# A change to a kernel

A Trainium2 kernel in Tile. Each change is traced through the code before it is run; then its result is given, and at the end why.

## The inputs

From the reference program:

~~~python
D_MODEL = 1024
BATCH = 1
SEQ = 2048
DEPTH = 1
HG_HEADS = 8
HG_DK = 128
HG_DV = D_MODEL // HG_HEADS
HG_CHUNK = 64
RET_HEADS = 8
RET_DV = D_MODEL // RET_HEADS
RET_DK = RET_DV // 2
RET_CHUNK = 128
ROPE_BASE = 10000.0
EPS = 1e-6
HG_Q = HG_HEADS * HG_DK
HG_V = HG_HEADS * HG_DV
RET_Q = RET_HEADS * RET_DK
RET_V = RET_HEADS * RET_DV
SPLITS = [HG_Q, HG_Q, HG_V, HG_V, RET_Q, RET_Q, RET_V, RET_V, D_MODEL, D_MODEL]
D_IN = sum(SPLITS)
kernel_name = "hybrid_hgrn2_retention_gated_block"
_drawn_inputs = setup_inputs
def setup_inputs(seed: int = 0) -> dict:
    key = jax.random.key(seed)
    ks = jax.random.split(key, 12)
    f32 = jnp.float32
    x = jax.random.normal(ks[0], (BATCH, SEQ, D_MODEL), f32)
    c = jax.random.normal(ks[1], (BATCH, D_MODEL), f32)
    norm_g = 1.0 + 0.05 * jax.random.normal(ks[2], (DEPTH, D_MODEL), f32)
    w_ada = 0.5 * D_MODEL ** -0.5 * jax.random.normal(ks[3], (DEPTH, D_MODEL, 3 * D_MODEL), f32)
    b_ada = 0.02 * jax.random.normal(ks[4], (DEPTH, 3 * D_MODEL), f32)
    w_in = D_MODEL ** -0.5 * jax.random.normal(ks[5], (DEPTH, D_MODEL, D_IN), f32)
    hg_lb_logits = 0.5 * jax.random.normal(ks[6], (DEPTH + 1, HG_Q), f32)
    hg_norm_g = 1.0 + 0.05 * jax.random.normal(ks[7], (DEPTH, HG_V), f32)
    ret_norm_g = 1.0 + 0.05 * jax.random.normal(ks[8], (DEPTH, RET_V), f32)
    w_out = D_MODEL ** -0.5 * jax.random.normal(ks[9], (DEPTH, D_MODEL, D_MODEL), f32)
    final_g = 1.0 + 0.05 * jax.random.normal(ks[10], (D_MODEL,), f32)
    return {"x": x, "c": c, "norm_g": norm_g, "w_ada": w_ada, "b_ada": b_ada,
            "w_in": w_in, "hg_lb_logits": hg_lb_logits, "hg_norm_g": hg_norm_g,
            "ret_norm_g": ret_norm_g, "w_out": w_out, "final_g": final_g}
def setup_inputs(seed=0):
    import zlib
    import numpy as np
    out = dict(_drawn_inputs(seed))
    spreads = {}
    factors = {'norm_g': 4.096, 'b_ada': 3.833, 'hg_lb_logits': 8.0, 'hg_norm_g': 8.0, 'ret_norm_g': 8.0}
    for name, (base, spread) in spreads.items():
        noise = np.random.default_rng([zlib.crc32(name.encode()), seed]).standard_normal(out[name].shape)
        drawn = base * np.exp(spread * noise) if base else spread * noise
        out[name] = __import__('jax').numpy.asarray(drawn.astype(out[name].dtype))
    for name, factor in factors.items():
        out[name] = (out[name] * factor).astype(out[name].dtype)
    return out
~~~

## The kernel

This version passes the check below. Parts that the changes do not touch are left out, as marked.

~~~python
from contextlib import ExitStack, contextmanager
from itertools import chain
import concourse.bass as bass
import concourse.tile as tile
from concourse import mybir
from concourse.masks import make_identity
from concourse._compat import with_exitstack
F32 = mybir.dt.float32
F32R = mybir.dt.float32r
I32 = mybir.dt.int32
U8 = mybir.dt.uint8
AF = mybir.ActivationFunctionType
ALU = mybir.AluOpType
AX = mybir.AxisListType
PSUM = bass.MemoryType.PSUM
DRAM = bass.MemoryType.DRAM
EPS = 1e-6
D = 1024
L = 2048
P = 128
KT = D // P
H = 8
NP = H // 2
SB = 1024
NSB = L // SB
BLK = 512
NBLK = SB // BLK
CH = SB // P
NA = 28
# ... lines 30 to 57 stand in the diff
    nc = tc.nc
    V, S, G = nc.vector, nc.scalar, nc.gpsimd
    class InOrder:
        def matmul(self, **kw):
            return tc.keep_in_program_order(nc.tensor.matmul(**kw))
        def transpose(self, **kw):
            return tc.keep_in_program_order(nc.tensor.transpose(**kw))
    PE = InOrder()
    cpool = ctx.enter_context(tc.tile_pool(name="cpool", bufs=1))
    apool = ctx.enter_context(tc.tile_pool(name="apool", bufs=1))
    wpool = ctx.enter_context(tc.tile_pool(name="wpool", bufs=1))
    upool = ctx.enter_context(tc.tile_pool(name="upool", bufs=1))
    dpool = ctx.enter_context(tc.tile_pool(name="dpool", bufs=1, space=DRAM))
    pp = ctx.enter_context(tc.tile_pool(name="pp", bufs=1, space=PSUM))
    small = {"o": 2, "lv": 1, "x0": 1, "x1": 1, "v": 1}
    def bank(name, tag):
        return pp.tile([P, 512], F32, name=name, tag=tag, bufs=small[tag])
    def tmp(name, cols=512):
        return upool.tile([P, cols], F32, name=name, tag="tp", bufs=NTP)
    def dram(name, shape):
        return dpool.tile(shape, F32, name=name, tag=name)
    def const(name, shape, src, dt=F32):
# ... lines 80 to 83 left out
    def const_(name, shape, src, dt=F32):
# ... lines 85 to 87 left out
    NC = 4 * NBLK
# ... lines 89 to 96 left out
        G.tensor_copy(out=dmsk, in_=m32[:, 64:66].unsqueeze(1).broadcast_to([P, NC, 2]))
        for t, src in lates:
            nc.sync.dma_start(out=t, in_=src)
        V.tensor_scalar(out=epsx, in0=epsx, scalar1=float(P), scalar2=None, op0=ALU.mult)
        V.tensor_scalar(out=gnt, in0=gnt, scalar1=float(P) ** 0.5, scalar2=None, op0=ALU.mult)
    ident = cpool.tile([P, P], F32, name="ident", tag="ident")
# ... lines 103 to 108 left out
    xrows = []
    xwhere = [("f", 1)] + [("k", 2)] * 2 + [("q", 2)] * 2 + [("A", NA)] * 3
    for t in range(8):
        tag, bufs = xwhere[t]
        n = {"f": 2 * 513, "k": 1025, "q": 1024, "A": 1024}[tag]
        pool = apool if tag == "A" else upool
        xrows.append(pool.tile([P, n], F32, name=f"xrow{t}", tag=tag, bufs=bufs)[:, 0:1024])
# ... lines 116 to 118 left out
        load_rows(t)
    ng = const("ng", [P, KT], a["ng_t"])
    bad = const("bad", [P, 2 * KT], a["bada_t"])
# ... lines 122 to 127 stand in the diff
    V.tensor_scalar(out=bad[:, KT : 2 * KT], in0=bad[:, KT : 2 * KT], scalar1=1.0, scalar2=None, op0=ALU.add)
    def lower_bounds():
        lbt = tmp("lbt", 4 * H)
        V.tensor_tensor(out=lbt[:, 0:H], in0=lg[:, 0:H], in1=lg[:, H : 2 * H], op=ALU.max)
        V.tensor_tensor(out=lbt[:, H : 2 * H], in0=lg[:, 0:H], in1=lbt[:, 0:H], op=ALU.subtract)
        V.tensor_tensor(out=lbt[:, 2 * H : 3 * H], in0=lg[:, H : 2 * H], in1=lbt[:, 0:H], op=ALU.subtract)
        S.activation(out=lbt[:, H : 3 * H], in_=lbt[:, H : 3 * H], func=AF.Exp)
        V.tensor_tensor(out=lbt[:, 3 * H : 4 * H], in0=lbt[:, H : 2 * H], in1=lbt[:, 2 * H : 3 * H], op=ALU.add)
# ... lines 136 to 141 stand in the diff
            G.tensor_scalar(out=ss, in0=ss, scalar1=n * EPS, scalar2=None, op0=ALU.add)
        else:
            G.tensor_tensor(out=ss, in0=ss, in1=eps, op=ALU.add)
        G.tensor_tensor(out=dst, in0=ss, in1=mhalf.broadcast_to([P, w]), op=ALU.pow)
    epsx = const_("epsx", [P, H], a["epsx"])
# ... lines 147 to 156 stand in the diff
            self.lanes = []
            self.side = []
            self.late = []
# ... lines 160 to 180 left out
        def post(self, wait, fn):
            self.posts.append((self.now + wait, fn))
        def deliver(self, all_=False):
            some = False
            for x in list(self.posts):
                if all_ or x[0] <= self.now:
                    self.posts.remove(x)
                    x[1]()
                    some = True
            return some
# ... lines 191 to 221 left out
    bg = Background()
    held = {}
    def take(tag, cap):
        n = 0
        while held.get(tag, 0) >= cap:
            bg.force()
            n += 1
            if n > 400:
                raise RuntimeError(f"no {tag} is freed")
        if n:
            print("forced", tag, n)
        held[tag] = held.get(tag, 0) + 1
    def give(tag, n=1):
        held[tag] -= n
    combos = {}
    CNAMES = ("A11", "A12", "A22", "S1", "S3", "S2", "S4")
    def halves(t):
        return t[:, 0, :], t[:, 1, :]
    def a_tile(name):
        return halves(apool.tile([P, 2, 512], F32R, name=name, tag="A", bufs=NA))
    def split_into(t, src):
# ... lines 243 to 251 stand in the diff
        use("S3", h21)
        V.tensor_tensor(out=h11, in0=h22, in1=h11, op=ALU.subtract)
        use("S2", h11)
        V.tensor_tensor(out=h12, in0=h12, in1=h11, op=ALU.add)
        use("S4", h12)
    def resident(sb, j):
        def use(nm, src):
# ... lines 259 to 264 stand in the diff
        made = []
        for i in range(2):
            w = apool.tile([P, 1024], F32, name=f"wa{kt}_{i}", tag="A", bufs=NA)
# ... lines 268 to 270 left out
    def row_of_c():
        scb = apool.tile([P, 1024], F32, name="scb", tag="A", bufs=NA)
# ... lines 273 to 284 left out
    def ada(kt, ws, scb):
        m = mods[:, 2 * kt : 2 * kt + 2]
        for i in range(2):
            w = ws[i]
            V.tensor_tensor_reduce(
                out=w, in0=w, in1=scb, scale=1.0, scalar=bad[:, i * KT + kt : i * KT + kt + 1], op0=ALU.mult, op1=ALU.add,
                accum_out=m[:, i : i + 1],
            )
        V.scalar_tensor_tensor(
            out=m[:, 1:2], in0=m[:, 1:2], scalar=float(D) ** 0.5, in1=ng[:, kt : kt + 1], op0=ALU.mult, op1=ALU.mult
        )
        modp[kt], amul[kt] = m[:, 0:1], m[:, 1:2]
    def wsrc(q, b):
        kind, n = QUADS[q][1:]
        k, side = 2 * (b // 2), b % 2
        src, col = {
            "a": (lambda: a["w_a"][n // 2], 2 * (n % 2) + side),
            "v": (lambda: a["w_c"][n // 2], n % 2 + 2 * side),
            "b": (lambda: a["w_b"][n], side),
            "A": (lambda: a["w_d"][n], 2 * side),
            "B": (lambda: a["w_d"][n], 1 + 2 * side),
        }[kind]
# ... lines 307 to 313 stand in the diff
            self.parts = {}
# ... lines 315 to 330 stand in the diff
                nc.scalar.dma_start(out=as_src(t), in_=wsrc(q, {11: 0, 12: 2}.get(b, b)))
                self.nload += 1
        def have(self, q, b):
            while (q, b) not in self.raw:
                if not self.free:
                    raise RuntimeError(f"no weight tile for {QUADS[q]} {b}")
                self.load(0)
            return self.raw[q, b]
        def drop(self, q, b):
            del self.raw[q, b]
            self.free += 1
        def add(self, out, x, y):
            V.tensor_tensor(out=out, in0=x, in1=y, op=ALU.add)
        def split(self, t):
# ... lines 345 to 360 stand in the diff
                    y = [z.rearrange("p (k two h d) -> p two k h d", k=4, h=2, two=2) for z in t]
                    for two in range(2):
                        split_into([z[:, two] for z in y], x[:, two])
# ... lines 364 to 378 stand in the diff
        def pump(self, upto):
            while self.nsplit < min(upto, len(seq)):
                m, q = seq[self.nsplit]
                self.split(halves(wpool.tile([P, 2, 512], F32R, name=f"b{m}_{q}", tag="bw", bufs=NBW)))
    PRIO = 400
    W = Weights()
    ACOMBO = {1: "A11", 2: "A12", 3: "S4", 4: "A22", 5: "S1", 6: "S2", 7: "S3"}
    xb, yb, vb = {}, {}, {}
    def product_step(ps, m, q, j, first, last):
        sb = QUADS[q][0]
        at = combos[sb, ACOMBO[m], j]
        bt = W.parts[m, q]
        at_j = j % 2 * 2 + j // 2
        ls = [z[:, at_j * P : (at_j + 1) * P] for z in bt]
        for n, (x, y) in enumerate(((0, 0), (0, 1), (1, 0))):
            PE.matmul(
                out=ps, lhsT=ls[x], rhs=at[y], start=first and n == 0, stop=last and n == 2,
                skip_group_check=True,
            )
# ... lines 398 to 400 left out
        t = upool.tile([P, 512], F32, name=nm, tag="cc", bufs=NCC)
        S.activation(out=t, in_=ps, func=AF.Copy)
# ... lines 403 to 429 left out
    def xtag(q):
        return f"x{q % 2}"
# ... lines 432 to 449 left out
    hdone, rdone, vsent, rsent, usent, gsent, hfin = {}, {}, {}, {}, {}, {}, {}
    us = {}
    vd = {(h, sb): dram(f"vd{h}_{sb}", [SB, P]) for h in range(H) for sb in range(NSB)}
# ... lines 453 to 464 stand in the diff
            take_a(sb, n, ch, tb, z)
        elif kind == "v":
            take_v(sb, n, ch, tb, z)
        elif kind == "b":
            take_b(sb, n, ch, tb, z)
        else:
            take_g(sb, n, "AB".index(kind), ch, tb, z)
    def take_a(sb, h, ch, tb, z):
# ... lines 473 to 480 left out
            fkq[h, sb] = (f, k, q)
        f, k, q = fkq[h, sb]
# ... lines 483 to 493 stand in the diff
        if (ch, tb) == (0, 1):
            bg.lanes.append(tree(h, sb, f, k, q))
            bg.lanes.append(hgrn_out(h, sb))
    def take_v(sb, h, s, tb, z):
        y = tmp(f"vt{s}_{h}_{sb}_{tb}")
        V.transpose(out=y, in_=z)
        dst = (vdr[h // 2, sb][h % 2] if s else vd[h, sb])[tb * BLK : (tb + 1) * BLK, :]
        def store():
            for i in range(4):
                nc.sync.dma_start(
                    out=dst[:, 32 * i : 32 * i + 32].rearrange("(b a) j -> a b j", a=32),
# ... lines 505 to 511 stand in the diff
    def tables():
        for i, nm in enumerate(("cos", "sin")):
            x, y = tmp(f"tab{i}"), tmp(f"tabt{i}")
# ... lines 515 to 526 left out
    def load_rot(q, tb):
        b = QUADS[q][0] * NBLK + tb
        ct, sn = tmp(f"ct{q}_{tb}"), tmp(f"sn{q}_{tb}")
        sl = slice(b * BLK, (b + 1) * BLK)
        nc.sync.dma_start(out=ct, in_=lin[0, :, sl].unsqueeze(0).broadcast_to([4, 32, BLK]))
        for two in range(2):
            nc.sync.dma_start(
                out=sn[64 * two : 64 * two + 64, :], in_=lin[1 + two, :, sl].unsqueeze(0).broadcast_to([2, 32, BLK])
            )
        rots[tb] = ct, sn
    def take_b(sb, p, s, tb, z):
        b = sb * NBLK + tb
        nm = f"{s}_{p}_{b}"
        ct, sn = rots[tb]
        sw = tmp(f"sw{nm}")
        r = tmp(f"ro{nm}") if (s, tb) == (0, 1) else z
        V.tensor_tensor(out=sw[64:128, :], in0=z[0:64, :], in1=sn[0:64, :], op=ALU.mult)
# ... lines 544 to 566 stand in the diff
        n = 0
        while usent.get((s, h, b), bg.now) > bg.now - 5.0:
            bg.force()
            n += 1
            if n > 400:
# ... lines 572 to 582 stand in the diff
        nm = f"{s}_{h}_{b}"
        if ch == 0:
            sg = tmp(f"sz{nm}")
# ... lines 586 to 593 left out
        else:
            S.activation(out=z, in_=z, func=AF.Sigmoid)
            if tb == 1:
                gpart[1] = z
# ... lines 598 to 606 stand in the diff
        else:
            m = half.pop((h, b))
            V.tensor_tensor(out=m, in0=m, in1=u, op=ALU.add)
# ... lines 610 to 616 stand in the diff
        NU = NBLK
        f0 = upool.tile([P, NU], F32, name=f"f0{nm}", tag="f0", bufs=2)
        V.tensor_copy(out=f0, in_=f[:, :, 0])
        kk = k[:, 0 : NU * 512]
# ... lines 621 to 623 left out
        V.tensor_tensor(out=qk0, in0=q16[:, :, 0], in1=k16[:, :, 0], op=ALU.mult)
# ... lines 625 to 629 left out
        for li in range(7):
# ... lines 631 to 698 left out
            if m == 8:
                for r0 in range(0, P, 32):
# ... lines 701 to 731 stand in the diff
        for i in range(n):
            S.activation(out=junk, in_=pos[i], func=AF.Square, accum_out=ss[:, i : i + 1])
# ... lines 734 to 746 stand in the diff
            nc.sync.dma_start(out=st, in_=std[h])
# ... lines 748 to 776 stand in the diff
                while True:
                    ahead(n)
# ... lines 779 to 782 left out
                po = bank(f"poh{h}_{gc}", "o")
                sl = slice(n * P, (n + 1) * P)
# ... lines 785 to 790 left out
                if gc == 0:
                    V.tensor_copy(out=st, in_=po[:, P : 2 * P])
                elif not last:
# ... lines 794 to 802 stand in the diff
                        hfin[h, sb] = True
                        hnext[0] = (h + 1) % H
# ... lines 805 to 809 left out
    hnext = [0]
    rnext = [(0, 0)]
    def retention(p, sb):
        h0 = 2 * p
        g0 = sb * CH
        while rnext[0] != (sb, p):
            yield True
        rs = upool.tile([P, P], F32, name=f"rs{p}_{sb}", tag="rs", bufs=1)
        if sb:
            nc.sync.dma_start(out=rs, in_=rstd_d[p])
        qks, kzs, vrs, scms, age, u = {}, {}, {}, {}, {}, {}
        rows = [slice(64 * j, 64 * j + 64) for j in range(2)]
        dT = upool.tile([P, 256], F32, name=f"dT{p}_{sb}", tag="dT", bufs=1)
        nc.sync.dma_start(out=dT, in_=a["dT"][:, h0 * P : (h0 + 2) * P])
        def fetch(n):
            g = g0 + n
            qks[n] = upool.tile([P, 2, P], F32, name=f"rqk{p}_{g}", tag="rqk", bufs=NQP)
            sl = slice(n * P, (n + 1) * P)
            nc.sync.dma_start(out=qks[n], in_=rd[p, sb][:, :, sl].rearrange("s p t -> p s t"))
# ... lines 829 to 838 stand in the diff
            while nf < CH and nf <= n + 1:
                b = sb * NBLK + nf // 4
# ... lines 841 to 843 left out
                fetch(nf)
                nf += 1
# ... lines 846 to 856 stand in the diff
            last = g == L // P - 1
# ... lines 858 to 863 stand in the diff
                vb_ = [vrs[m][:, j, :] for j in range(2)]
                po = bank(f"por{p}_{g}", "o")
                pos = [po[:, 0:P], pt[:, 1, P : 2 * P]]
# ... lines 867 to 871 left out
                if not last:
                    for j, r in enumerate(rows):
                        PE.matmul(out=x[r, :], lhsT=kzs[m][:, r], rhs=vb_[j], start=True, stop=True)
# ... lines 875 to 880 stand in the diff
                        out=rs, in0=rs, scalar=gC[:, p : p + 1], in1=x, op0=ALU.mult, op1=ALU.add
                    )
# ... lines 883 to 885 left out
                for j in range(2):
                    PE.matmul(
# ... lines 888 to 900 stand in the diff
                        nc.sync.dma_start(out=rstd_d[p], in_=rs)
            n += 1
# ... lines 903 to 905 left out
        for tb in range(NBLK):
            b = sb * NBLK + tb
            rb = upool.tile([P, 512], F32, name=f"rb{b}", tag="mu", bufs=4)
            for t in range(4):
                ss = upool.tile([P, 2], F32, name=f"xss{b}_{t}", tag="ss", bufs=4)
# ... lines 911 to 950 left out
    def change_h(sb):
        for nm in ("A12", "S1", "A11", "S4", "S2", "S3", "A22"):
            for j in range(4):
# ... lines 954 to 956 left out
                split_into(t, x)
                yield
# ... lines 959 to 973 stand in the diff
        def turned(tb, kt):
            ps = bank(f"xps{tb}_{kt}", ("lv", "v")[tb])
            for n in range(4):
# ... lines 977 to 1031 stand in the diff
        for kt in range(KT):
            w = tmp(f"wg{j}_{kt}")
            nc.sync.dma_start(out=w, in_=a["w_gate"][j, kt])
# ... lines 1035 to 1042 left out
        for _ in range(2):
            yield
        ps = bank(f"gps{j}", "lv")
        PE.matmul(out=ps, lhsT=ones, rhs=acc, start=True, stop=True)
        V.tensor_tensor(out=acc, in0=ps, in1=bgt, op=ALU.add)
        nc.sync.dma_start(out=gated[j], in_=acc)
    def load_wo():
        for nh in range(2):
            gate[nh] = upool.tile([P, 512], F32, name=f"gate{nh}", tag="mu", bufs=4)
            nc.sync.dma_start(out=gate[nh], in_=gated[nh])
            for kt in range(KT):
                w = tmp(f"wr{kt}_{nh}")
                nc.sync.dma_start(out=w, in_=a["w_o"][kt // 2, nh][:, kt % 2, :])
                t = wod[kt, nh] = a_tile(f"wo{kt}_{nh}")
                V.tensor_tensor(out=w, in0=w, in1=gate[nh], op=ALU.mult)
# ... lines 1058 to 1070 left out
    def out_half(t, nh):
        if nh == 0:
            xts[t] = apool.tile([P, 1024], F32, name=f"xo{t}", tag="A", bufs=NA)
            nc.sync.dma_start(out=xts[t], in_=a["x"][t * P : (t + 1) * P, :])
            sss[t] = upool.tile([P, 2], F32, name=f"oss{t}", tag="ss", bufs=4)
        xh = [xts[t][:, i * 512 : (i + 1) * 512] for i in range(2)]
        ss = sss[t]
        fg = pro["fg"]
        ps = bank(f"ops{t}_{nh}", ("x0", "x1", "v")[pro["n"] % 3])
        pro["n"] += 1
        for kt in range(KT):
# ... lines 1082 to 1088 left out
        V.tensor_tensor(out=xh[nh], in0=xh[nh], in1=ps, op=ALU.add)
# ... lines 1090 to 1099 left out
        V.tensor_tensor(out=r[:, 0:1], in0=ss[:, 1:2], in1=ss[:, 0:1], op=ALU.add)
        rstd_of(r[:, 0:1], r[:, 0:1], D)
        S.activation(out=xh[0], in_=xh[0], func=AF.Copy, scale=r[:, 0:1])
        V.scalar_tensor_tensor(
            out=xh[1], in0=xh[1], scalar=r[:, 0:1], in1=fg[:, 512:1024], op0=ALU.mult, op1=ALU.mult
        )
# ... lines 1106 to 1122 stand in the diff
        if QUADS[q] == (1, "a", 5) and m == 1:
            bg.side.append(chain(ada_row(0), ada_row(1)))
        if (m, q) == (1, mid):
            pro["h"] = change_h(1)
        if (m, q - mid) in NEXT:
            some(pro["h"], NEXT[m, q - mid])
        if q == NQ - 1:
# ... lines 1130 to 1133 left out
            if m == 4:
                pro["fg"] = apool.tile([P, 1024], F32, name="fg", tag="A", bufs=NA)
                nc.sync.dma_start(out=pro["fg"], in_=a["fg"].broadcast_to([P, 1024]))
                V.tensor_scalar(
                    out=pro["fg"], in0=pro["fg"], scalar1=float(D) ** 0.5, scalar2=None, op0=ALU.mult
# ... lines 1139 to 1148 stand in the diff
    nm = 1
    for t, nh in order:
        while nm < min(t + 3, L // P):
            if nm == CH:
                bg.drain()
# ... lines 1154 to 1156 left out
    bg.drain()
# ... lines 1158 to 1169 left out
    dT = np.where(rel >= 0, 0.125 / xi[:, :, None], 0.0)
    dT = dT.transpose(1, 0, 2).reshape(P, H * P)
    epsx = (EPS / xi**2).T
    zeta = (np.exp(lg[:, None] * (P - 1.0 - idx)) * 0.125).T
# ... lines 1174 to 1240 left out
~~~

## The check

Each version is built for the chip and then run in the instruction-level simulator with its race detector on. The run must end, and the outputs must be finite and agree with the reference within bounds. A version can fail by a data race, a semaphore race, a deadlock, NaN or inf, wrong values, a read of memory that it has not written, or a refusal by the build. The simulator fills memory that was never written with NaN and refuses most reads of bytes that still belong to an earlier tile. Tile gives a tile its slot at its first write; tiles of one tag take their slots in the order in which the code first writes them, while other ready work may be reordered; a deadlock over slots is found when the kernel is built. The race detector takes semaphore waits and drains, with what follows from them, as order. Queue order serves between TensorE's matmuls and transposes, except in the row-tile case below; on another engine it does not order a compute instruction's write after an earlier compute instruction's read, whatever the distance. It also counts as data races, when nothing orders them, two engines on one PSUM bank and 32-partition quadrant, reads included; two matmuls from different row tiles of one tiling mode into one bank and quadrant; and two Pool instructions in which different Q7 cores both read or both write the same 16 partitions, the cores being counted from each operand's start partition. A wait on an engine's compute instruction covers its earlier compute instructions. Most reads of SBUF or PSUM bytes last written under another tensor's name are refused, padding included.

## Change 1, to the kernel above

~~~diff
--- before.py
+++ after.py
@@ -30,28 +30,21 @@
 NBW = 3
 NR = 5
 NCC = 5
-NTP = 5
+NTP = 4
 NQP = 3
-NVH = 3
-GAP = 7.0
-FIRST = 3
+NVH = 2
+GAP = 8.0
+FIRST = 2
 ORDER = """a0 v0 b0 v1 a1 b1 v2 a2 A0 B0 v3 a3 A1 B1 v4 b2 a4 A2 B2 v5 a5 A3 B3 v6 b3 a6 A4 B4 v7 a7 A5 B5 B6 A6 B7 A7"""
 def all_quads():
     return [(sb, x[0], int(x[1])) for sb in range(NSB) for x in ORDER.split()]
 QUADS = all_quads()
 NQ = len(QUADS)
 def product_order():
-    made = [(5, 0), (3, 0)]
-    for i in range(NQ):
-        nxt = i + 1
-        if i + 1 < FIRST:
-            made += [(6, i), (5, nxt), (7, i), (3, nxt), (4, i)]
-        elif i < FIRST:
-            made += [(6, i), (2, nxt), (7, i), (5, nxt), (4, i)]
-        elif i + 1 < NQ:
-            made += [(1, i), (3, i), (6, i), (2, nxt), (7, i), (5, nxt), (4, i)]
-        else:
-            made += [(1, i), (3, i), (6, i), (7, i), (4, i)]
+    made = [(5, 1), (3, 1), (6, 1)]
+    for i in range(1, NQ):
+        n = i + 1
+        made += [(2, n), (7, i), (1, n), (5, n), (4, i), (3, n), (6, n)] if n < NQ else [(7, i), (4, i)]
     return made
 @with_exitstack
 def tile_hybrid(ctx: ExitStack, tc: tile.TileContext, a: dict, out: bass.AP):
@@ -122,6 +115,7 @@
     lg = const("lg", [P, 2 * H], a["lb_t"])
     lb = cpool.tile([P, H], F32, name="lb", tag="lb")
     omlb = cpool.tile([P, H], F32, name="omlb", tag="omlb")
+    nomlb = cpool.tile([P, H], F32, name="nomlb", tag="nomlb")
     sc = cpool.tile([P, KT], F32, name="sc", tag="sc")
     S.activation(out=sc, in_=cT, func=AF.Sigmoid)
     V.tensor_tensor(out=sc, in0=sc, in1=cT, op=ALU.mult)
@@ -136,6 +130,7 @@
         V.reciprocal(lbt[:, 3 * H : 4 * H], lbt[:, 3 * H : 4 * H])
         V.tensor_tensor(out=lb, in0=lbt[:, H : 2 * H], in1=lbt[:, 3 * H : 4 * H], op=ALU.mult)
         V.tensor_scalar(out=omlb, in0=lb, scalar1=-1.0, scalar2=1.0, op0=ALU.mult, op1=ALU.add)
+        V.tensor_scalar(out=nomlb, in0=lb, scalar1=1.0, scalar2=-1.0, op0=ALU.mult, op1=ALU.add)
     def rstd_of(dst, ss, n, eps=None):
         w = ss.shape[-1]
         if eps is None:
@@ -147,10 +142,9 @@
     gC = const_("gC", [P, NP], a["gC"])
     zeta = const_("zeta", [P, H], a["zeta"])
     gnt = const_("gnt", [P, 2 * H], a["gn"].rearrange("s n (j e) -> e (s n j)", j=2))
-    af = cpool.tile([P, NC, P], F32, name="af", tag="af")
-    G.memset(af, 0.0)
     ad = cpool.tile([P, NC, 32], F32, name="ad", tag="ad")
     G.memset(ad, 0.0)
+    junk = cpool.tile([P, P], F32, name="junk", tag="junk")
     mT_dram = [dram(f"mT{sb}_{b}", [H, P, BLK]) for sb in range(NSB) for b in range(NBLK)]
     class Background:
         def __init__(self):
@@ -243,9 +237,8 @@
         S.activation(out=t[0], in_=src, func=AF.Copy)
         return V.tensor_tensor(out=t[1], in0=src, in1=t[0], op=ALU.subtract)
     def combine(h11, h12, h21, h22, use):
-        use("A11", h11)
-        use("A12", h12)
-        use("A22", h22)
+        for nm, t in (("A11", h11), ("A12", h12), ("A22", h22)):
+            use(nm, t)
         V.tensor_tensor(out=h22, in0=h21, in1=h22, op=ALU.subtract)
         use("S1", h22)
         V.tensor_tensor(out=h21, in0=h11, in1=h21, op=ALU.subtract)
@@ -259,6 +252,9 @@
             t = combos[sb, nm, j] = a_tile(f"{nm}_{sb}_{j}")
             split_into(t, src)
         return use
+    def sums_of(sb, j):
+        use = resident(sb, j)
+        return lambda nm, src: use(nm, src) if nm[0] == "S" else None
     modp, amul = {}, {}
     mods = cpool.tile([P, 2 * KT], F32, name="mods", tag="mods")
     def ada_load(kt):
@@ -307,7 +303,7 @@
         return src()[k : k + 2, :, :, col * P : (col + 1) * P].rearrange("k p i c -> p i k c")
     def as_src(t):
         return t.rearrange("p (i k c) -> p i k c", k=2, i=2)
-    seq = [(m, q) for q in range(FIRST) for m in (1, 2)] + product_order()
+    seq = [(1, 1), (2, 1)] + product_order()
     class Weights:
         def __init__(self):
             self.raw = {}
@@ -315,16 +311,16 @@
             self.nload = 0
             self.nsplit = 0
             self.free = NR
-            self.order = [(q, m + 10) for q in range(FIRST) for m in (1, 2)]
+            self.order = [(1, 11), (1, 12)]
             for m, q in seq:
-                want = {2: (2,), 5: (0, 1), 3: (3,)}.get(m, ())
+                want = {2: (2,), 1: (0,), 5: (1,), 3: (3,)}.get(m, ())
                 if q < FIRST:
                     want = {5: (0, 1), 3: (3,), 6: (2,)}.get(m, ())
                 self.order += [(q, b) for b in want]
         def tile(self, nm):
             self.free -= 1
             return wpool.tile([P, 512], F32, name=nm, tag="r", bufs=NR)
-        def load(self, reserve=1):
+        def load(self, reserve=0):
             while self.nload < len(self.order) and self.free > reserve:
                 q, b = self.order[self.nload]
                 t = self.raw[q, b] = self.tile(f"w{q}_{b}")
@@ -345,16 +341,12 @@
             m, q = seq[self.nsplit]
             have = self.have
             with tc.high_priority(offset=PRIO):
+                first = q < FIRST
                 if m == 5:
-                    b11, b12 = have(q, 0), have(q, 1)
-                    if not self.free:
-                        raise RuntimeError("no tile for a sum of weights")
-                    z = self.raw[q, 5] = self.tile(f"wz{q}")
-                    self.add(z, b11, b12)
+                    self.add(have(q, 0), have(q, 0), have(q, 1))
                 elif m == 6:
-                    self.add(have(q, 5), have(q, 5), have(q, 3))
-                first = q < FIRST
-                b = {1: 11 if first else 0, 2: 12 if first else 2, 3: 3, 4: 2, 5: 5, 6: 5, 7: 1}[m]
+                    self.add(have(q, 0), have(q, 0), have(q, 3))
+                b = {1: 11 if first else 0, 2: 12 if first else 2, 3: 3, 4: 2, 5: 0, 6: 0, 7: 1}[m]
                 src = have(q, b)
                 if QUADS[q][1] == "b":
                     x = src.rearrange("p (k h two d) -> p two k h d", k=4, h=2, two=2)
@@ -364,15 +356,13 @@
                 else:
                     split_into(t, src)
                 if m == 6:
-                    self.add(have(q, 2), have(q, 2), have(q, 5))
+                    self.add(have(q, 2), have(q, 2), have(q, 0))
                     self.add(have(q, 1), have(q, 1), have(q, 3))
             if m == 6:
-                self.drop(q, 5)
+                self.drop(q, 0)
                 self.drop(q, 3)
-            if m in (1, 7, 4) or first and m == 2:
+            if m in (7, 4) or first and m < 3:
                 self.drop(q, b)
-            if m == 5 and first:
-                self.drop(q, 0)
             self.parts[m, q] = t
             self.nsplit += 1
             self.load()
@@ -453,12 +443,13 @@
     vdr = {(p, sb): dram(f"vdr{p}_{sb}", [2, SB, P]) for p in range(NP) for sb in range(NSB)}
     ud = {(s, h, b): dram(f"ud{s}_{h}_{b}", [P, 512]) for s in range(2) for h in range(H) for b in range(2 * NSB)}
     rd = {(p, sb): dram(f"rd{p}_{sb}", [2, P, SB]) for p in range(NP) for sb in range(NSB)}
-    kzd = {(p, sb): dram(f"kzd{p}_{sb}", [SB, P]) for p in range(NP) for sb in range(NSB)}
     std = [dram(f"std{h}", [P, P]) for h in range(H)]
     rstd_d = [dram(f"rsd{p}", [P, P]) for p in range(NP)]
     gated = dram("gated", [2, P, 512])
     fkq = {}
+    seq_q = [0]
     def deliver(q, ch, tb, z):
+        seq_q[0] = q
         sb, kind, n = QUADS[q]
         b = sb * NBLK + tb
         if kind == "a":
@@ -483,11 +474,12 @@
         sg = tmp(f"sg{h}_{sb}_{ch}_{tb}")
         S.activation(out=sg, in_=z, func=AF.Sigmoid)
         if ch == 0:
-            V.tensor_scalar(
-                out=f[:, tb, 0:512], in0=sg, scalar1=omlb[:, h : h + 1], scalar2=lb[:, h : h + 1], op0=ALU.mult, op1=ALU.add
+            S.activation(
+                out=f[:, tb, 0:512], in_=sg, func=AF.Identity, scale=omlb[:, h : h + 1], bias=lb[:, h : h + 1]
             )
-            V.tensor_scalar(
-                out=k[:, tb * 512 : (tb + 1) * 512], in0=f[:, tb, 0:512], scalar1=-1.0, scalar2=1.0, op0=ALU.mult, op1=ALU.add
+            S.activation(
+                out=k[:, tb * 512 : (tb + 1) * 512], in_=sg, func=AF.Identity, scale=nomlb[:, h : h + 1],
+                bias=omlb[:, h : h + 1],
             )
         else:
             V.tensor_tensor(out=q[:, tb * 512 : (tb + 1) * 512], in0=z, in1=sg, op=ALU.mult)
@@ -505,7 +497,7 @@
                     in_=y[32 * i : 32 * i + 32, :].rearrange("a (b j) -> a b j", j=32),
                 )
             vsent[s, h, sb * NBLK + tb] = bg.now
-        bg.post(3.0, store)
+        bg.post(5.0, store)
         if (s, tb) == (0, 1) and h % 2:
             bg.lanes.insert(0, retention(h // 2, sb))
     lin = dram("lin", [3, 32, L])
@@ -544,23 +536,13 @@
         V.tensor_tensor(out=sw[0:64, :], in0=z[64:128, :], in1=sn[64:128, :], op=ALU.mult)
         V.tensor_tensor(out=r, in0=z, in1=ct, op=ALU.mult)
         V.tensor_tensor(out=r, in0=r, in1=sw, op=ALU.add)
-        if s == 1:
-            V.transpose(out=sw, in_=r)
         def store():
             dst = rd[p, sb][s].rearrange("(h two d) t -> two h d t", two=2, d=32)[:, :, :, tb * BLK : (tb + 1) * BLK]
             for two in range(2):
                 nc.sync.dma_start(out=dst[two], in_=r[64 * two : 64 * two + 64, :])
-            if s == 1:
-                kz = kzd[p, sb][tb * BLK : (tb + 1) * BLK, :]
-                for i in range(4):
-                    c0 = (i % 2) * 64 + (i // 2) * 32
-                    nc.sync.dma_start(
-                        out=kz[:, c0 : c0 + 32].rearrange("(b a) j -> a b j", a=32),
-                        in_=sw[32 * i : 32 * i + 32, :].rearrange("a (b j) -> a b j", j=32),
-                    )
             rsent[s, p, b] = bg.now
-        bg.post(4.0, store)
-    gpart, mus, half = {}, {}, {}
+        bg.post(6.0, store)
+    gpart, mus, uts, half, waits = {}, {}, {}, {}, {}
     def fetch_u(q, tb):
         sb, kind, h = QUADS[q]
         s, b = "AB".index(kind), sb * NBLK + tb
@@ -572,11 +554,13 @@
                 raise RuntimeError(f"no u {s} {h} {b}")
         if n:
             print("forced u", s, h, b, n)
-        ut = mus[s, tb] = upool.tile([P, 512], F32, name=f"mu{s}_{h}_{b}", tag="mu", bufs=4)
-        for i in range(4):
-            nc.sync.dma_start(
-                out=ut[32 * i : 32 * i + 32, :].rearrange("e (c j t) -> e c j t", c=4, j=4),
-                in_=ud[s, h, b].rearrange("(j e) (c i t) -> i e c j t", j=4, c=4, i=4)[i],
+        ut = mus[h, s, tb] = upool.tile([P, 512], F32, name=f"mu{s}_{h}_{b}", tag="mu", bufs=4)
+        nc.sync.dma_start(out=ut, in_=ud[s, h, b])
+    def turned_u(h, s, tb, tag):
+        ps = uts[h, s, tb] = bank(f"uT{h}_{s}_{tb}", tag)
+        for c in range(4):
+            PE.transpose(
+                out=ps[:, c * P : (c + 1) * P], in_=mus[h, s, tb][:, c * P : (c + 1) * P], identity=ident
             )
     def take_g(sb, h, s, ch, tb, z):
         b = sb * NBLK + tb
@@ -598,9 +582,15 @@
                 return
             g = gpart.pop(0)
             V.tensor_tensor(out=g, in0=g, in1=z, op=ALU.mult)
-        u = mus.pop((s, tb))
+        if tb == 0:
+            meet(sb, h, s, tb, g)
+        else:
+            waits[0] = (xtag(seq_q[0]), h, s, tb, lambda: meet(sb, h, s, tb, g))
+    def meet(sb, h, s, tb, g):
+        b = sb * NBLK + tb
+        u = mus.pop((h, s, tb))
         V.scalar_tensor_tensor(
-            out=u, in0=g, scalar=gnt[:, s * H + h : s * H + h + 1], in1=u, op0=ALU.mult, op1=ALU.mult
+            out=u, in0=g, scalar=gnt[:, s * H + h : s * H + h + 1], in1=uts.pop((h, s, tb)), op0=ALU.mult, op1=ALU.mult
         )
         if (h, b) not in half:
             half[h, b] = u
@@ -610,7 +600,7 @@
             def store():
                 nc.sync.dma_start(out=mT_dram[b][h], in_=m)
                 msent[h, b] = bg.now
-            bg.post(3.0, store)
+            bg.post(8.0, store)
     msent = {}
     def tree(h, sb, f, k, q):
         nm = f"{h}_{sb}"
@@ -701,31 +691,17 @@
                     S.activation(out=af[r0 : r0 + 32, :, r0 : r0 + 32], in_=ad[r0 : r0 + 32], func=AF.Copy)
         tl = upool.tile([P, NC], F32, name=f"tl{nm}", tag="tl", bufs=2)
         V.tensor_copy(out=tl.rearrange("p (j c) -> p j c", j=NU), in_=f[:, :, 0:4])
-        ff = f.rearrange("p j t -> p (j t)")[:, 0 : NU * 512]
-        placed = kk.rearrange("p (c d) -> p c d", c=NC)
-        age = {}
+        give("f")
+        yield
         for bb in range(NBLK):
-            V.transpose(out=ff[:, bb * 512 : (bb + 1) * 512], in_=kk[:, bb * 512 : (bb + 1) * 512])
-            dk = dpool.tile([P, 512], F32, name=f"dk{nm}_{bb}", tag="dk", bufs=2 * NBLK)
-            def fetch(bb=bb, dk=dk):
-                for j in range(4):
-                    nc.sync.dma_start(
-                        out=placed[32 * j : 32 * j + 32, 4 * bb : 4 * bb + 4, :].rearrange("r c (i t) -> r c i t", i=4),
-                        in_=dk.rearrange("(i r) (c j t) -> j r c i t", i=4, c=4, j=4)[j],
-                    )
-                age[bb] = bg.now
-            def store(bb=bb, dk=dk, fetch=fetch):
-                nc.sync.dma_start(out=dk, in_=ff[:, bb * 512 : (bb + 1) * 512])
-                if bb == NBLK - 1:
-                    give("f")
-                bg.post(4.0, fetch)
-            bg.post(4.0 + 2.0 * bb, store)
-        for bb in range(NBLK):
-            while bb not in age or bg.now < age[bb] + 9.0:
-                yield True
-            us[h, sb * NBLK + bb] = (q, kk, tl, f0)
-            yield True
-    def normed(pos, dsts, nm, junk, eps=None):
+            yield
+            ps = bank(f"kT{nm}_{bb}", "lv")
+            ks = kk[:, bb * 512 : (bb + 1) * 512]
+            for c in range(4):
+                PE.transpose(out=ps[:, c * P : (c + 1) * P], in_=ks[:, c * P : (c + 1) * P], identity=ident)
+            S.activation(out=ks, in_=ps, func=AF.Copy)
+            us[h, sb * NBLK + bb] = (q, kk, tl, f0, bg.now)
+    def normed(pos, dsts, nm, eps=None):
         n = len(pos)
         ss = upool.tile([P, 2], F32, name=f"ss{nm}", tag="ss", bufs=4)
         rr = upool.tile([P, 2], F32, name=f"rr{nm}", tag="rr", bufs=4)
@@ -734,13 +710,12 @@
         rstd_of(rr[:, 0:n], ss[:, 0:n], P, eps)
         for i in range(n):
             S.activation(out=dsts[i], in_=pos[i], func=AF.Copy, scale=rr[:, i : i + 1])
-    def turn_u(s, h, b, u):
-        y = tmp(f"ut{s}_{h}_{b}")
-        V.transpose(out=y, in_=u.rearrange("p c e -> p (c e)"))
+    def send_u(s, h, b, c, u):
         def store():
-            nc.sync.dma_start(out=ud[s, h, b], in_=y)
-            usent[s, h, b] = bg.now
-        bg.post(3.0, store)
+            nc.sync.dma_start(out=ud[s, h, b][:, (c - 1) * P : (c + 1) * P], in_=u.rearrange("p c e -> p (c e)"))
+            if c == 3:
+                usent[s, h, b] = bg.now
+        bg.post(5.0, store)
     def hgrn_out(h, sb):
         st = upool.tile([P, P], F32, name=f"st{h}_{sb}", tag="st", bufs=2)
         if sb:
@@ -748,29 +723,34 @@
         vs, age = {}, {}
         def fetch(n):
             b = sb * NBLK + n // 4
-            vs[n] = upool.tile([P, P], F32, name=f"vh{h}_{sb}_{n}", tag="vh", bufs=NVH)
-            nc.sync.dma_start(out=vs[n], in_=vd[h, sb][n * P : (n + 1) * P, :])
-            age[n] = bg.now
+            t = upool.tile([P, 2, P], F32, name=f"vh{h}_{sb}_{n}", tag="vh", bufs=NVH)
+            nc.sync.dma_start(out=t, in_=vd[h, sb][n * P : (n + 2) * P, :].rearrange("(c t) e -> t c e", t=P))
+            for c in range(2):
+                vs[n + c] = t[:, c, :]
+                age[n + c] = bg.now
         nf = 0
         def ahead(n):
             nonlocal nf
-            while nf < CH and nf <= n + 1:
+            while nf < CH and nf <= n + 2:
                 t = vsent.get((0, h, sb * NBLK + nf // 4))
-                if t is None or t > bg.now - 5.0:
+                if t is None or t > bg.now - 6.0:
                     return
                 fetch(nf)
-                nf += 1
+                nf += 2
         for bb in range(NBLK):
             b = sb * NBLK + bb
-            while (h, b) not in us:
+            while (h, b) not in us or (bb == 0 and h != hnext[0]):
                 if bb == 0 and h == hnext[0]:
                     ahead(0)
                 yield True
-            q, ktok, tl, f0 = us[h, b]
+            q, ktok, tl, f0, made = us[h, b]
+            while bg.now < made + 5.0:
+                yield True
             if b:
                 V.tensor_scalar(out=st, in0=st, scalar1=f0[:, bb : bb + 1], scalar2=None, op0=ALU.mult)
-            u = upool.tile([P, 4, P], F32, name=f"uh{h}_{b}", tag="uh", bufs=1)
             for cc in range(4):
+                if cc % 2 == 0:
+                    u = upool.tile([P, 2, P], F32, name=f"uh{h}_{b}_{cc}", tag="uh", bufs=2)
                 n = 4 * bb + cc
                 gc = 4 * b + cc
                 last = gc == L // P - 1
@@ -794,9 +774,10 @@
                     V.scalar_tensor_tensor(
                         out=st, in0=st, scalar=tl[:, n : n + 1], in1=po[:, P : 2 * P], op0=ALU.mult, op1=ALU.add
                     )
-                normed([o], [u[:, cc, :]], f"h{h}_{gc}", po[:, 2 * P : 3 * P])
+                normed([o], [u[:, cc % 2, :]], f"h{h}_{gc}")
+                if cc % 2:
+                    send_u(0, h, b, cc, u)
                 if cc == 3:
-                    turn_u(0, h, b, u)
                     if bb == NBLK - 1:
                         give("q")
                         give("k")
@@ -829,10 +810,8 @@
             age[n] = bg.now
         def fetch_v(n):
             g = g0 + n
-            kzs[n] = upool.tile([P, P], F32, name=f"rkz{p}_{g}", tag="rkz", bufs=2)
             vrs[n] = upool.tile([P, 2, P], F32, name=f"vr{p}_{g}", tag="vr", bufs=2)
             sl = slice(n * P, (n + 1) * P)
-            nc.sync.dma_start(out=kzs[n], in_=kzd[p, sb][sl, :])
             nc.sync.dma_start(out=vrs[n], in_=vdr[p, sb][:, sl, :].rearrange("j t e -> t j e"))
         n = nf = 0
         while n <= CH:
@@ -846,11 +825,6 @@
             if n < CH and (n not in age or bg.now < age[n] + 6.0):
                 yield True
                 continue
-            if n:
-                for j, r in enumerate(rows):
-                    S.activation(
-                        out=kzs[n - 1][:, r], in_=kzs[n - 1][:, r], func=AF.Copy, scale=zeta[:, h0 + j : h0 + j + 1]
-                    )
             if n < CH:
                 fetch_v(n)
             m, g = n - 1, g0 + n - 1
@@ -858,6 +832,8 @@
             pt = pp.tile([P, 2, 512], F32, name=f"rt{p}_{g0 + n}", tag="rt", bufs=1)
             x = pt[:, 0, P : 2 * P]
             if n < CH:
+                kz = pt[:, 1, 2 * P : 3 * P]
+                PE.transpose(out=kz, in_=qks[n][:, 1, :], identity=ident)
                 for j, r in enumerate(rows):
                     PE.matmul(out=pt[:, j, 0:P], lhsT=qks[n][r, 1, :], rhs=qks[n][r, 0, :], start=True, stop=True)
             if n:
@@ -875,6 +851,9 @@
             if n < CH:
                 scms[n] = upool.tile([P, 2, P], F32, name=f"scm{p}_{g0 + n}", tag="scm", bufs=2)
                 V.tensor_tensor(out=scms[n], in0=pt[:, :, 0:P], in1=dT.rearrange("p (j t) -> p j t", j=2), op=ALU.mult)
+                kzs[n] = upool.tile([P, P], F32, name=f"rkz{p}_{g0 + n}", tag="rkz", bufs=2)
+                for j, r in enumerate(rows):
+                    S.activation(out=kzs[n][:, r], in_=kz[:, r], func=AF.Copy, scale=zeta[:, h0 + j : h0 + j + 1])
             if n:
                 if g and not last:
                     V.scalar_tensor_tensor(
@@ -888,13 +867,13 @@
                         out=pos[j], lhsT=scms[m][:, j], rhs=vb_[j], start=g == 0, stop=True, skip_group_check=True
                     )
                 b = g // 4
-                if m % 4 == 0:
+                if m % 2 == 0:
                     for j in range(2):
-                        u[j] = upool.tile([P, 4, P], F32, name=f"ur{h0 + j}_{b}", tag="ur", bufs=2)
-                normed(pos, [u[j][:, m % 4, :] for j in range(2)], f"r{p}_{g}", po[:, 2 * P : 3 * P], epsx[:, h0 : h0 + 2])
-                if m % 4 == 3:
+                        u[j] = upool.tile([P, 2, P], F32, name=f"ur{h0 + j}_{g}", tag="ur", bufs=4)
+                normed(pos, [u[j][:, m % 2, :] for j in range(2)], f"r{p}_{g}", epsx[:, h0 : h0 + 2])
+                if m % 2:
                     for j in range(2):
-                        turn_u(1, h0 + j, b, u[j])
+                        send_u(1, h0 + j, b, m % 4, u[j])
                 if m == CH - 1:
                     rnext[0] = (sb, p + 1) if p + 1 < NP else (sb + 1, 0)
                     if not last:
@@ -959,15 +938,14 @@
     def opening():
         was = {0: ada_load(0)}
         scb = row_of_c()
-        W.load()
         was[4] = ada_load(4)
         for t in range(4, 8):
             load_rows(t)
-        rs = {}
+        sqj = upool.tile([P, 1024], mybir.dt.bfloat16, name="sqj", tag="tp", bufs=NTP)
+        raws = {}
         def stats(t):
             ss = upool.tile([P, 2], F32, name=f"x0ss{t}", tag="ss", bufs=4)
-            sq = pp.tile([P, 2, 512], F32, name=f"x0sq{t}", tag="rt", bufs=1)
-            S.activation(out=sq.rearrange("p a b -> p (a b)"), in_=xrows[t], func=AF.Square, accum_out=ss[:, 0:1])
+            S.activation(out=sqj, in_=xrows[t], func=AF.Square, accum_out=ss[:, 0:1])
             r = upool.tile([P, 2], F32, name=f"x0r{t}", tag="rr", bufs=4)
             rstd_of(r[:, 0:1], ss[:, 0:1], D)
             S.activation(out=xrows[t], in_=xrows[t], func=AF.Copy, scale=r[:, 0:1])
@@ -977,55 +955,101 @@
                 PE.transpose(
                     out=ps[:, n * P : (n + 1) * P], in_=xrows[4 * tb + n][:, kt * P : (kt + 1) * P], identity=ident
                 )
-            x = tmp(f"h0_{tb}_{kt}")
+            if tb:
+                x = tmp(f"h0_{tb}_{kt}")
+            else:
+                if kt < 4:
+                    raws[kt] = apool.tile([P, 2, 512], F32, name=f"h0_{kt}", tag="A", bufs=NA)
+                x = raws[kt % 4][:, kt // 4, :]
             S.activation(out=x, in_=ps, func=AF.Identity, scale=amul[kt], bias=modp[kt])
             return x
+        def split_a(tb, kt, x):
+            if kt < 4 and tb:
+                t = [upool.tile([P, 512], F32R, name=f"A21_{kt}_{i}", tag="mu", bufs=4) for i in range(2)]
+                split_into(t, x)
+                return t
+            nm = "A22" if tb else ("A11", "A12")[kt // 4]
+            t = combos[0, nm, kt % 4] = a_tile(f"{nm}_0_{kt % 4}")
+            split_into(t, x)
+            return t
+        hs, ats = {}, {}
+        KO = [0, 4, 1, 5, 2, 6, 3, 7]
+        def prepare(tb, s):
+            kt = KO[s]
+            if tb == 0:
+                ada(kt, was.pop(kt), scb)
+            hs[tb, kt] = turned(tb, kt)
+            ats[tb, kt] = split_a(tb, kt, hs[tb, kt])
+        def plain_step(ps, b, at, kt):
+            j = kt % 4
+            at_j = j % 2 * 2 + j // 2
+            ls = [z[:, at_j * P : (at_j + 1) * P] for z in plain[b]]
+            for n, (x, y) in enumerate(((0, 0), (0, 1), (1, 0))):
+                PE.matmul(
+                    out=ps, lhsT=ls[x], rhs=at[y], start=kt == KO[0] and n == 0, stop=kt == KO[-1] and n == 2,
+                    skip_group_check=True,
+                )
+        def part_tile(nm, tag, bufs):
+            return [upool.tile([P, 512], F32R, name=f"{nm}_{x}", tag=tag, bufs=bufs) for x in range(2)]
         for t in range(4):
             stats(t)
-        hs = {}
-        KO = [0, 4, 1, 5, 2, 6, 3, 7]
-        for i in range(2 * FIRST):
-            m, q = seq[i]
-            if i < NBW:
-                t = halves(wpool.tile([P, 2, 512], F32R, name=f"b{m}_{q}", tag="bw", bufs=NBW))
+        plain = {}
+        def plain_split(b):
+            w = W.tile(f"wp{b}")
+            nc.scalar.dma_start(out=as_src(w), in_=wsrc(0, b))
+            if b < 3:
+                t = halves(wpool.tile([P, 2, 512], F32R, name=f"bp{b}", tag="bw", bufs=NBW))
             else:
-                tag, bufs = ("cc", NCC) if i < NBW + 2 else ("ur", 2)
-                t = [upool.tile([P, 512], F32R, name=f"b{m}_{q}_{x}", tag=tag, bufs=bufs) for x in range(2)]
-            W.split(t)
-        for s, kt in enumerate(KO):
+                t = part_tile("bp3", "cc", NCC)
+            split_into(t, w)
+            W.free += 1
+            plain[b] = t
+        for b in (0, 1):
+            plain_split(b)
+        prepare(0, 0)
+        for b in (2, 3):
+            plain_split(b)
+        W.load()
+        W.split(part_tile("b1_1", "cc", NCC))
+        W.split(halves(upool.tile([P, 2, 512], F32R, name="b2_1", tag="af", bufs=1)))
+        two = pp.tile([P, 2, 512], F32, name="c01_y1", tag="rt", bufs=1)
+        acc = {(0, 0): bank("c00", "o"), (1, 0): bank("c10", "o"), (1, 1): bank("c11", "x0"), (0, 1): two[:, 0, :]}
+        xb[1], yb[1] = bank("x1", "x1"), two[:, 1, :]
+        for s in range(KT + 2):
+            if s < 2:
+                for t in (4 + 2 * s, 5 + 2 * s):
+                    stats(t)
             if s + 2 < KT:
                 was[KO[s + 2]] = ada_load(KO[s + 2])
-            ada(kt, was.pop(kt), scb)
-            hs[0, kt] = turned(0, kt)
-            if s == 1:
-                for t in range(4, 8):
-                    stats(t)
-                hs[1, 0] = turned(1, 0)
-            if s:
-                hs[1, kt] = turned(1, kt)
-            if s % 2:
-                j = s // 2
-                combine(hs.pop((0, j)), hs.pop((0, 4 + j)), hs.pop((1, j)), hs.pop((1, 4 + j)), resident(0, j))
-                if s == 1:
-                    two = pp.tile([P, 2, 512], F32, name="xy2", tag="rt", bufs=1)
-                    xb[0], yb[0] = bank("x0", "x0"), bank("y0", "o")
-                    xb[1], yb[1] = bank("x1", "x1"), bank("y1", "o")
-                    xb[2], yb[2] = two[:, 0, :], two[:, 1, :]
-                for q in range(FIRST):
-                    product_step(xb[q], 1, q, j, j == 0, j == 3)
-                    product_step(yb[q], 2, q, j, j == 0, j == 3)
-        for q in range(FIRST):
-            W.parts.pop((1, q))
-            W.parts.pop((2, q))
+            if s + 1 < KT:
+                prepare(0, s + 1)
+            if 0 <= s - 1 < KT:
+                prepare(1, s - 1)
+            if s < KT:
+                kt = KO[s]
+                for ch in range(2):
+                    plain_step(acc[ch, 0], 2 * (kt // 4) + ch, ats[0, kt], kt)
+                m, j = 1 + kt // 4, kt % 4
+                product_step(yb[1] if m == 2 else xb[1], m, 1, j, j == 0, j == 3)
+            if s >= 2:
+                kt = KO[s - 2]
+                for ch in range(2):
+                    plain_step(acc[ch, 1], 2 * (kt // 4) + ch, ats[1, kt], kt)
+                if kt >= 4:
+                    j = kt - 4
+                    combine(hs.pop((0, j)), hs.pop((0, 4 + j)), hs.pop((1, j)), hs.pop((1, 4 + j)), sums_of(0, j))
+        for m in (1, 2):
+            W.parts.pop((m, 1))
+        after(2, 1)
         lower_bounds()
+        for ch, tb in ((0, 0), (1, 0), (1, 1), (0, 1)):
+            deliver(0, ch, tb, acc[ch, tb])
+        after(1, 1)
         late_consts()
         tables()
-        load_rot(2, 0)
-        for q in range(FIRST):
-            after(2, q)
-            if q == 0:
-                after(1, q)
     opening()
+    af = upool.tile([P, NC, P], F32, name="af", tag="af", bufs=1)
+    G.memset(af, 0.0)
     gate, wod, mts, xts, sss, pro = {}, {}, {}, {}, {}, {}
     def ada_row(j):
         acc = upool.tile([P, 512], F32, name=f"acc{j}", tag="mu", bufs=4)
@@ -1106,17 +1130,25 @@
         for i in range(2):
             nc.sync.dma_start(out=out[t * P : (t + 1) * P, i * 512 : (i + 1) * 512], in_=xh[i])
         del mts[t], xts[t]
+    def meet_last():
+        tag, h, s, tb, fn = waits.pop(0)
+        turned_u(h, s, tb, tag)
+        fn()
     def some(gen, n):
         for _ in range(n):
             next(gen, None)
     NEXT = {(1, 0): 4, (3, 0): 4, (6, 0): 4, (2, 1): 4, (7, 0): 4, (4, 0): 4, (1, 1): 4}
     mid = max(i for i, q in enumerate(QUADS) if q[0] == 0)
-    for i in range(2 * FIRST, len(seq)):
+    for i in range(2, len(seq)):
         m, q = seq[i]
         kind = QUADS[q][1]
+        if m == 6 and 0 in waits:
+            meet_last()
+        if kind in "AB" and m == 6:
+            turned_u(QUADS[q][2], "AB".index(kind), 0, "v")
         if kind in "AB" and m in (2, 1):
             fetch_u(q, 2 - m)
-        if kind == "b" and m in (1, 6) and q >= FIRST:
+        if kind == "b" and m in (2, 6):
             load_rot(q, m // 6)
         if QUADS[q] == (0, "a", 5) and m == 1:
             bg.side.append(next_h(1))
@@ -1139,10 +1171,7 @@
                 )
                 out_m(0)
         product(i)
-        if q < FIRST and m == 5 and q:
-            after(1, q)
-        if (m, q) == (6, 2):
-            load_rot(2, 1)
+    meet_last()
     pro["n"] = 0
     T0 = 2
     order = [(t, nh) for nh in range(2) for t in range(T0)] + [(t, nh) for t in range(T0, L // P) for nh in range(2)]
~~~

### Trace

1. The diff in order.
- Constants: NTP 5 to 4, NVH 3 to 2, GAP 8.0, FIRST 2. The line `NA = 28` above them stays.
- `product_order`: starts at quad 1, with a new order of products.
- `nomlb` (cpool [P,8]) is added and written in `lower_bounds`.
- `af` leaves cpool, and `junk` [P,128] arrives.
- `combine`: the same uses, in a loop. `sums_of` keeps only the S names.
- Weights: the sum is made in place in block 0, reserve 0, new drops.
- `kzd` is gone. `take_a` computes f and k on ScalarE.
- Stores are posted later. `fetch_u` becomes one plain DMA, and PE transposes go into tags v and x0/x1.
- `tree` transposes k through `lv`. `normed` uses the SBUF junk. `send_u` sends pairs of chunks.
- `hgrn_out` fetches two chunks per tile.
- `retention` transposes k in the `rt` bank pair.
- `opening` is rewritten: `sqj` in tp, `raws` in tag A, `A21` in mu, plain products for quad 0, b2_1 in tag af.
- Main loop: `meet_last`, `turned_u`.

2. Weights, by hand. `self.order` begins (1,11), (1,12), (1,0), (1,1), (1,3), (1,2), (2,2), (2,0). Each `plain_split` takes one tile and gives the count back. `W.load()` then takes five and leaves free 0. Split (1,1) drops 11 and loads (1,2). Split (2,1) drops 12 and loads (2,2). (5,1) adds in place and drops nothing. (3,1) drops nothing. (6,1) drops blocks 0 and 3, so (2,0) and (2,1) come in. (7,1) drops 1 and (2,3) comes in. For quad 2, (1,2) stands before (5,2), so block 0 is read before `self.add(have(q, 0), have(q, 0), have(q, 1))` overwrites it. `have` never meets free 0 with a block missing in this stretch.

3. Plain product of quad 0. `plain_step(acc[ch, 0], 2 * (kt // 4) + ch, ats[0, kt], kt)` takes B11/B12 for kt below 4 and B21/B22 above, which is the ordinary product. The at_j formula equals that of `product_step`. The start flag falls on kt 0 and the stop flag on kt 7. The banks are o, o, x0, x1 and the two of rt, with turning in lv and v: eight in all, and no two accumulation groups share a bank. The Trainium skill (PSUM) says that `first_mm` clears a whole bank per quadrant, and here each group has its own bank.

4. f and k. f = omlb·sg + lb. k = nomlb·sg + omlb with nomlb = lb − 1, so k = (1 − lb)(1 − sg) = 1 − f. `lower_bounds()` comes before the first `deliver`. The values agree.

5. Do the tp slots suffice with four? `sqj` holds one until stats(7), in trip s=1. The tb=1 tiles: kt 0 at s=1, kt 4 at s=2, kt 1 at s=3. `combine` for j=0 runs at s=3 and lets two go. At most three are held, beside `sqj`. That fits.

6. Do the mu slots suffice? A21_0 takes two at s=1 and is read at s=2. A21_1 takes two at s=3. A21_2, at s=5, waits for the readers of s=2, which do not depend on it. This closes.

7. Does tag A suffice? Every tile of it is 4096 bytes per partition, and there are 28 slots. The tb=0 activations used to live in `tmp`. Now `raws[kt] = apool.tile([P, 2, 512], F32, name=f"h0_{kt}", tag="A", bufs=NA)` puts them in A, and `x = raws[kt % 4][:, kt // 4, :]` places kt=j and kt=4+j in one tile.
Lasting tiles: `split_a` makes A11_0_j and A12_0_j for tb=0 and A22_0_j for tb=1, 12 in all. `sums_of` passes S1, S3, S2 and S4 to `resident`, which calls `a_tile`: 16 more. Together these are 28, all of NA.

8. Trips by hand.
- s=0: kt=0 makes raws[0] and A11_0_0.
- s=3: s−2=1 gives kt=4, so `combine` for j=0 makes four S tiles. raws[0] is freed after its last reader.
- s=6: kt=3 makes raws[3] and A11_0_3.
- s=7: kt=7 fills the second half of raws[3] and makes A12_0_3.
- s=8: A22_0_3 is made by `prepare(1, 7)`.
- s=9: s−2=7 gives kt=7, so `combine` for j=3 runs. Before it, 12 A-names and S tiles for j=0,1,2 (12) make 24. raws[3] makes 25. S1_0_3 is 26, S3_0_3 is 27, S2_0_3 is 28. Then `V.tensor_tensor(out=h12, in0=h12, in1=h11, op=ALU.add)` and `use("S4", h12)`.

9. Can raws[3] be released before S4_0_3 needs its slot? h12 is hs[0,7], which is raws[3][:, 1, :]. `use` calls `split_into(t, src)`, whose first write, `S.activation(out=t[0], in_=src, func=AF.Copy)`, reads raws[3], and the subtraction that follows reads it again. S4_0_3 gets its slot at that first write, so 29 slots must exist at once.

10. Might one of the other 27 be finished by then? Their readers are the later products: `product_order` gives (1,n), (2,n), (3,n), (4,n), (5,n), (6,n), (7,n) for n=2 on. ACOMBO maps these to A11, A12, S4, A22, S1, S2, S3, and each `product` walks j. Quad 2 is still in sb 0, so every resident tile has readers to come, and PE is kept in program order.
Could those readers run ahead? No: tiles are released only after all their accessors, and the sb 0 products of m=3 need S4_0_3 for j=3. The matmuls behind them in PE order wait too. A11, used by (1,n) of later quads, stays held. The wait is a cycle: S4_0_3 needs a slot, raws[3] waits for S4_0_3's own split, and the others wait for products behind it. Reordering of ready work cannot break this.

11. Remaining places, briefly. `af` takes its slot after b2_1, whose readers are the opening's y products; both are 4096 bytes, and G.memset covers af in full. The retention transpose output sits in bank 1, columns 256 to 383, away from the scores and `pos[1]` (128 to 255); its bank readers and bits would need the left-out lines. Pool growth is small (nomlb 32 bytes, junk 512, vh 512), against 2048 saved in tp and 4096 moved with af. No race or wrong value in these is met before the slot cycle, which stops the build.

12. Weighing. The count of 29 live tiles in a tag of 28 follows from printed lines and holds on every schedule. It is found while the kernel is built, before any race or value could be seen. The forecast is a deadlock over slots of tag A at S4_0_3.

Verdict before the run: it deadlocks (chance of passing: 5 in 100).

### Result

The version deadlocked.

~~~text
DeadlockException: Deadlock detected!
Tile dT1_0_3695 (needed by I-3696, InstDMACopy from kernel.py::804) is waiting for a slot of tag 'dT' of pool 'upool' (bufs=1); all of that tag's slots are held by dT0_0_1649.
Tile f1_0_1537 (needed by I-1540, InstMemset from kernel.py::471) is waiting for a slot of tag 'f' of pool 'upool' (bufs=1); all of that tag's slots are held by f0_0_760.
Tile w2_3_878 (needed by I-879, InstDMACopy from kernel.py::327) is waiting for a slot of tag 'r' of pool 'wpool' (bufs=5); all of that tag's slots are held by w1_1_325, w1_2_333, w2_0_828, w2_1_830, w2_2_338.
Tile b7_1_875 (needed by I-876, InstActivation from kernel.py::237) is waiting for a slot of tag 'bw' of pool 'wpool' (bufs=3); all of that tag's slots are held by b2_2_846, b3_1_819, b6_1_822.
Tile S4_0_3_745 (needed by I-746, InstActivation from kernel.py::237) is waiting for a slot of tag 'A' of pool 'apool' (bufs=28); all of that tag's slots are held by A11_0_0_305, A11_0_1_408, A11_0_2_486, A11_0_3_586, A12_0_0_370, A12_0_1_444, A12_0_2_544, A12_0_3_640, A22_0_0_454, A22_0_1_554, A22_0_2_650, A22_0_3_717, S1_0_0_516, S1_0_1_616, S1_0_2_695, S1_0_3_733, S2_0_0_524, S2_0_1_624, S2_0_2_703, S2_0_3_741, S3_0_0_520, S3_0_1_620, S3_0_2_699, S3_0_3_737, S4_0_0_528, S4_0_1_628, S4_0_2_707, h0_3_584.
If the tiles on a line above must be live at the same time, raise bufs= for their tag or give some of them another tag.
  line 1266, in kernel: with _tile.TileContext(nc) as tc:
~~~

## Trying a fix

Step 9 found it: S4_0_3 waits while h0_3_584 holds the twenty-eighth A slot. Moving kt=7 to `tmp` lets h0_3 go before S4's first write. Likely the same slip: at m=6 `load_rot` fills all four tp slots before `sw`; load tb=1 at m=7.

~~~diff
--- before.py
+++ after.py
@@ -956,5 +956,5 @@
                     out=ps[:, n * P : (n + 1) * P], in_=xrows[4 * tb + n][:, kt * P : (kt + 1) * P], identity=ident
                 )
-            if tb:
+            if tb or kt == 7:
                 x = tmp(f"h0_{tb}_{kt}")
             else:
@@ -1149,5 +1149,5 @@
         if kind in "AB" and m in (2, 1):
             fetch_u(q, 2 - m)
-        if kind == "b" and m in (2, 6):
+        if kind == "b" and m in (2, 7):
             load_rot(q, m // 6)
         if QUADS[q] == (0, "a", 5) and m == 1:
~~~

The last reader of h0_3 becomes the addition into h12, so S4_0_3 takes its slot as the twenty-eighth tile. In tp the new tile, h0_1_2, h0_1_6 and h0_1_3 are held at s=7: exactly four, and `combine` for j=2 then frees two. Loading tb=1 at m=7 still precedes its first use. SBUF does not grow. Later slot waits, or a race in the rewritten retention and u paths, may have been hidden. Chance of passing: 62 in 100.

The patched version deadlocked.

~~~text
DeadlockException: Deadlock detected!
Tile gate0_20082 (needed by I-20083, InstDMACopy from kernel.py::1076) is waiting for a slot of tag 'mu' of pool 'upool' (bufs=4); all of that tag's slots are held by mu0_7_2_20041, mu0_7_3_20080, mu1_7_2_19884, mu1_7_3_19923.
Tile sz0_7_2_20125 (needed by I-20126, InstActivation from kernel.py::570) is waiting for a slot of tag 'tp' of pool 'upool' (bufs=4); all of that tag's slots are held by wr0_0_20084, wr1_0_20090, wr2_0_20096, wr3_0_20102.
Tile uT7_1_1_20209 (needed by I-20210, InstMatmult from kernel.py::57) is waiting for a slot of tag 'x0' of pool 'pp' (bufs=1); all of that tag's slots are held by x70_19925.
If the tiles on a line above must be live at the same time, raise bufs= for their tag or give some of them another tag.
  line 1266, in kernel: with _tile.TileContext(nc) as tc:
~~~

### A second try, on top of the first

The first fault is gone: S4_0_3 no longer waits, and a second cycle shows at the end. gate0 waits for mu, held by mu0_7_2, mu0_7_3, mu1_7_2 and mu1_7_3. wr0_0 to wr3_0 fill tp, and `V.tensor_tensor(out=w, in0=w, in1=gate[nh], op=ALU.mult)` waits for gate0. Therefore sz0_7_2 gets no tp slot, its gate product cannot reach `meet`, and mu stays held; x70 likely waits behind it. `NTP = 4` set this off: five slots left one beside the four. A repair must keep the waiting `w` tiles out of tp. Tag r has the same size; the last block, w71_3, is requested when split (7,70) drops w70_1, before the load starts, so no weight queues behind a `w`.

~~~diff
--- before.py
+++ after.py
@@ -1076,5 +1076,5 @@
             nc.sync.dma_start(out=gate[nh], in_=gated[nh])
             for kt in range(KT):
-                w = tmp(f"wr{kt}_{nh}")
+                w = wpool.tile([P, 512], F32, name=f"wr{kt}_{nh}", tag="r", bufs=NR)
                 nc.sync.dma_start(out=w, in_=a["w_o"][kt // 2, nh][:, kt % 2, :])
                 t = wod[kt, nh] = a_tile(f"wo{kt}_{nh}")
~~~

sz0_7_2 then finds tp free, the last quads reach `meet`, mu is released and gate0 can be written. The `w` tiles take r slots as w70_2 and the blocks of quad 71 are split; nothing that frees mu depends on them. No space is added. The build should close unless a left-out line starts the load earlier. Races or wrong values in the rewritten retention and u paths remain the larger risk, since neither run reached the simulator. Chance of passing: 66 in 100.

The patched version passed the check.

The first run confirms the move of kt=7: S4_0_3 no longer waits. The second, not run on a chip, ends the gate0 cycle; the patch cures the fault. The `w` loads now share the five r slots with the weight blocks and may have to wait until a block is split. The m=7 hunk guesses when deliveries come in left-out lines and is not proven alone. Blaming NTP rests on them too, though the second message shows four `w` tiles in tp and sz0_7_2 next in line. "Before the load starts" is better supported: in that message mu0_7_3, fetched at product (1,71), is numbered before gate0, and split (7,70) comes before that product. The word "must" was too strong: a separate tag for `gate` might also serve.

## Why change 1 failed

The rule is in the message and the check's text: a tile gets a slot at its first write, only if one is free. A tile that this write itself still reads counts as live. Before the change the tb=0 activations lived in `tmp`, so they took no slot of tag A beside the lasting operands.

The second fault follows the same rule over two tags: tiles that wait for a load must not hold every slot that is needed to free that load's own slot.

On a chip. The build stops while the instructions are being ordered, so no program exists and nothing reaches a chip.

The trace in hindsight. The forecast was right; steps 7 and 9 decided it, and the first message bears out their count.

Step 8 has three trips wrong, since the call is `prepare(0, s + 1)`. "s=0: kt=0 makes raws[0]": kt 0 is prepared before the loop, and s=0 prepares kt 4. "s=6: kt=3 makes raws[3]": it is s=5. "s=7: kt=7 fills the second half": it is s=6.

Step 10 says the readers come "for n=2 on": products 5, 3, 6, 7 and 4 of quad 1 read the S tiles and A22 too, and (3,1) is the first to need S4. The cycle stands regardless.

Step 5 counted tp for the opening alone; the second cycle, in `load_wo`, lay beyond it. Step 11 left the retention banks open on left-out lines; the patched version passed with those lines unchanged.

To carry over. When temporaries move into a tag that also holds lasting tiles, count the live tiles at each allocation, including a source in that tag that the allocation's own first write still reads. When a tag loses a slot, repeat the count wherever its tiles wait for another tag.
